# A change to a kernel

A Trainium2 kernel in Tile. Each change is traced through the code before it is run; then its result is given, and at the end why.

## The inputs

From the reference program:

~~~python
D_MODEL = 1024
BATCH = 1
SEQ = 1024
DEPTH = 2
DEC_BATCH = 1
DEC_SEQ = 32
PAST_LEN = 256
CHUNK = 64
N_MIXERS = 2
N_SGU_LAYERS = (DEPTH + 1) // 2
N_POOL_LAYERS = DEPTH // 2
D_SGU = 2 * D_MODEL
SGU_GROUPS = 8
SGU_GROUP_DIM = D_SGU // SGU_GROUPS
SGU_LEN = 128
POOL_WINDOWS = (2, 4, 8, 16)
POOL_GROUPS = len(POOL_WINDOWS)
POOL_GROUP_DIM = D_MODEL // POOL_GROUPS
POOL_MAX_W = max(POOL_WINDOWS)
POOL_STATE = POOL_MAX_W - 1
D_FF = 4 * D_MODEL
N_MOD = 6
EPS = 1e-6
kernel_name = "hybrid_sgu_pool_stream_encoder_step"
_drawn_inputs = setup_inputs
def setup_inputs(seed: int = 0) -> dict:
    key = jax.random.key(seed)
    ks = jax.random.split(key, 20)
    f32 = jnp.float32
    nrm = lambda k, shape, s=1.0: (jax.random.normal(k, shape, f32) * s)
    return {
        "x_prompt": nrm(ks[0], (BATCH, SEQ, D_MODEL)),
        "x_sample": nrm(ks[1], (DEC_BATCH, DEC_SEQ, D_MODEL)),
        "cache_pool": nrm(ks[2], (N_POOL_LAYERS, DEC_BATCH, POOL_STATE, D_MODEL)),
        "c_prompt": nrm(ks[3], (BATCH, D_MODEL)),
        "c_sample": nrm(ks[4], (DEC_BATCH, D_MODEL)),
        "g_norm": 1.0 + nrm(ks[5], (DEPTH, 4, D_MODEL), 0.05),
        "w_ada": nrm(ks[6], (DEPTH, D_MODEL, N_MOD * D_MODEL), 0.5 * D_MODEL ** -0.5),
        "b_ada": nrm(ks[7], (DEPTH, N_MOD * D_MODEL), 0.02),
        "sgu_w_in": nrm(ks[8], (N_SGU_LAYERS, D_MODEL, 2 * D_SGU), D_MODEL ** -0.5),
        "sgu_g_v": 1.0 + nrm(ks[9], (N_SGU_LAYERS, D_SGU), 0.05),
        "sgu_w_s": nrm(ks[10], (N_SGU_LAYERS, SGU_GROUPS, SGU_LEN, SGU_LEN), SGU_LEN ** -0.5),
        "sgu_b_s": 1.0 + nrm(ks[11], (N_SGU_LAYERS, SGU_GROUPS, SGU_LEN), 0.1),
        "sgu_w_out": nrm(ks[12], (N_SGU_LAYERS, D_SGU, D_MODEL), D_SGU ** -0.5),
        "pool_w_grp": nrm(ks[13], (N_POOL_LAYERS, POOL_GROUPS, POOL_GROUP_DIM, POOL_GROUP_DIM), POOL_GROUP_DIM ** -0.5),
        "pool_scale": 1.0 + nrm(ks[14], (N_POOL_LAYERS, D_MODEL), 0.1),
        "ffn_w_up": nrm(ks[15], (DEPTH, D_MODEL, D_FF), D_MODEL ** -0.5),
        "ffn_w_down": nrm(ks[16], (DEPTH, D_FF, D_MODEL), D_FF ** -0.5),
    }
def setup_inputs(seed=0):
    import zlib
    import numpy as np
    out = dict(_drawn_inputs(seed))
    spreads = {}
    factors = {}
    for name, (base, spread) in spreads.items():
        noise = np.random.default_rng([zlib.crc32(name.encode()), seed]).standard_normal(out[name].shape)
        drawn = base * np.exp(spread * noise) if base else spread * noise
        out[name] = __import__('jax').numpy.asarray(drawn.astype(out[name].dtype))
    for name, factor in factors.items():
        out[name] = (out[name] * factor).astype(out[name].dtype)
    return out
~~~

## The kernel

This version passes the check below. Parts that the changes do not touch are left out, as marked.

~~~python
from collections import deque
from contextlib import ExitStack
import concourse.bass as bass
import concourse.tile as tile
from concourse import mybir
from concourse.masks import make_identity
from concourse._compat import with_exitstack
F32 = mybir.dt.float32
F32R = mybir.dt.float32r
AF = mybir.ActivationFunctionType
ALU = mybir.AluOpType
AX = mybir.AxisListType
P = 128
D = 1024
KB = D // P
SEQ = 1024
DEC = 32
SGU = 2048
FF = 4096
EPS = 1e-6
HALO = 16
NV = 2
TILES = [(0, 384, 0), (384, 384, 0), (768, 256, DEC)]
NT = len(TILES)
W_SLOTS = 16
RAW_SLOTS = 3
WINDOWS = (2, 4, 8, 16)
@with_exitstack
def tile_stream_encoder_step(
# ... lines 30 to 38 left out
    b_ada,
    sgu_w_in,
    sgu_g_v,
    sgu_w_s,
    sgu_b_s,
    sgu_w_out,
    pool_w_grp,
    pool_scale,
# ... lines 47 to 51 left out
    state_sgu_sample,
    state_pool_sample,
):
    nc = tc.nc
    act = nc.scalar.activation
    mm = nc.tensor.matmul
    time = {"pe": 0.0, "dve": 0.0}
    def tick(us):
        time["pe"] += us
        time["dve"] = max(time["dve"], time["pe"] - 3.0)
    def on_dve(op, fixed, rate):
        def run(out, *args, **kw):
            n = 1
            for k in out.shape[1:]:
                n *= k
            time["dve"] += fixed + n / rate
            return op(out, *args, **kw)
        return run
    tt = on_dve(nc.vector.tensor_tensor, 0.16, 930.0)
    stt = on_dve(nc.vector.scalar_tensor_tensor, 0.16, 840.0)
    ts = on_dve(nc.vector.tensor_scalar, 0.1, 930.0)
    def pool(name, **kw):
        return ctx.enter_context(tc.tile_pool(name=name, bufs=1, reuse_waits="tile", **kw))
    const = pool("const")
    work = pool("work")
    psum = pool("psum", space=bass.MemoryType.PSUM)
    dram = pool("dram", space=bass.MemoryType.DRAM)
    ncol = [p + s for _, p, s in TILES]
    segs = [
        [(0, p, 0)] + ([(p, s, 1)] if s else []) for _, p, s in TILES
    ]
    hh = [None] * NT
    hl = [None] * NT
    hs = const.tile([P, KB, 2 * DEC], F32R, name="hs")
    acc = [const.tile([P, KB, HALO + n], F32, name=f"acc{t}") for t, n in enumerate(ncol)]
    xd = [dram.tile([P, KB, n], F32, name=f"xd{t}") for t, n in enumerate(ncol)]
    vd = dram.tile([SEQ + DEC, SGU], F32, name="vd")
    LAST = [(0, 0, P), (P, 0, P), (ncol[-1] - P, P - DEC, DEC)]
    xtd = dram.tile([P, len(LAST), D], F32, name="xtd")
    ident = const.tile([P, P], F32, name="ident")
    make_identity(nc, ident)
    onesr = const.tile([P, P], F32R, name="ones")
    one = work.tile([P, 384], F32, tag="c", bufs=3, name="one")
    nc.vector.memset(one[:, :P], 1.0)
    nc.vector.tensor_copy(onesr, one[:, :P])
    ones = onesr.bitcast(F32)
    pick = const.tile([P, 64], F32, name="pick")
    nc.vector.memset(pick, 0.0)
    nc.vector.memset(pick[:, 31:32], 1.0)
    inv = const.tile([P, 16], F32, name="inv")
    epsT = const.tile([P, 1], F32, name="eps")
    nc.vector.memset(epsT, EPS * D / P)
    eps1 = const.tile([P, 1], F32, name="eps1")
    nc.vector.memset(eps1, EPS)
    for i in range(16):
        nc.vector.memset(inv[:, i : i + 1], 1.0 / (i + 1))
    def A(t, kb, c0=0, w=None):
        w = ncol[t] - c0 if w is None else w
        return acc[t][:, kb, HALO + c0 : HALO + c0 + w]
    def room(part, t, name, dtype=F32):
        return work.tile([P, KB, ncol[t]], dtype, tag=f"h{part}{t}", bufs=1, name=name)
    def ps_up(name):
        return psum.tile([P, 512], F32, tag="pu", bufs=2, name=name)
    def ps_dn(name):
        return psum.tile([P, 512], F32, tag="pd", bufs=3, name=name)
    def ps_ms(name):
        return psum.tile([P, 512], F32, tag="pm", bufs=3, name=name)
    def t_m(name):
        return work.tile([P, 384], F32, tag="m", bufs=3, name=name)
    def t_c(name):
        return work.tile([P, 384], F32, tag="c", bufs=3, name=name)
    def t_st(name):
        return work.tile([P, 4], F32, tag="st", bufs=6, name=name)
    def t_x(name, shape):
        return work.tile(shape, F32, tag="x3", bufs=3, name=name)
    def t_raw(name):
        return work.tile([P, 1024], F32, tag="raw", bufs=RAW_SLOTS, name=name)
# ... lines 129 to 139 left out
    for i, parts in enumerate(rows):
        n = sum(k for _, k in parts)
        raw = t_m(f"row{i}")
        at = 0
# ... lines 144 to 152 left out
        v = const.tile([P, n], F32, name=f"vec{i}")
        nc.vector.tensor_copy(v, pt[:, :n])
        vecs.append(v)
        if i == 2:
            csil = const.tile([P, KB, NV], F32, name="csil")
            nc.vector.tensor_copy(csil, pt[:, 64:80].rearrange("p (v k) -> p k v", v=NV))
            csil32 = work.tile([P, NV, 256], F32, tag="aa", bufs=1, name="csil32").rearrange(
# ... lines 160 to 167 left out
    def g_of(l, f):
        return gT[:, (l * 4 + f) * 8 : (l * 4 + f) * 8 + 8]
    ssx = const.tile([P, 9], F32, name="ssx")
    nc.vector.memset(ssx, 1.0)
    mod = const.tile([P, 2, 48, NV], F32, name="mod")
    coef = const.tile([P, 2, 4, NV, 8], F32, name="coef")
    stream = []
    witem = {}
    def add_w(key, ap, shape):
        stream.append(("w", key, ap, shape))
    def add_ada(l, j):
        sl, q = j // 2, j % 2
        stream.append(
            (
                "ada",
                (l, sl, q),
                w_ada[l][q * 512 : (q + 1) * 512, sl * 256 : (sl + 1) * 256].rearrange(
                    "(k p) f -> p k f", p=P
                ),
                (4, 256),
            )
        )
    def add_x(b):
        if b < 8:
            ap = x_prompt[0, b * P : (b + 1) * P, :]
        else:
            ap = x_sample[0]
        stream.append(("x", b, ap, None))
    def v_item(p, q):
        return (
            ("v", p, q),
            sgu_w_in[0][q * 256 : (q + 1) * 256, SGU + p * 512 : SGU + (p + 1) * 512].rearrange(
                "(k p) f -> p k f", p=P
            ),
            (2, 512),
        )
    def w_vpiece(p):
        for q in range(4):
            add_w(*v_item(p, q))
    def w_group(g):
        for k in range(2):
            f = 2 * g + k
            add_w(
                ("u", g, k),
                sgu_w_in[0][:, f * P : (f + 1) * P].rearrange("(k p) f -> p k f", p=P),
                (8, P),
            )
        for q in range(2):
            add_w(
                ("o", g, q),
                sgu_w_out[0][g * 256 : (g + 1) * 256, q * 512 : (q + 1) * 512].rearrange(
                    "(k p) d -> p k d", p=P
                ),
                (2, 512),
            )
    def w_chunk(n):
        l, c, _ = passes[n]
        for j in range(4):
            f = 4 * c + j
            add_w(
                ("up", n, j),
                ffn_w_up[l][:, f * P : (f + 1) * P].rearrange("(k p) f -> p k f", p=P),
                (8, P),
            )
        for q in range(4):
            add_w(
                ("dn", n, q),
                ffn_w_down[l][c * 512 : (c + 1) * 512, q * 256 : (q + 1) * 256].rearrange(
                    "(j p) d -> p j d", p=P
                ),
                (4, 256),
            )
    every = list(range(NT))
    passes = [(0, c, every) for c in range(6)]
    passes += [(0, c, [t]) for t in every for c in (6, 7)]
    passes += [(1, c, [t]) for t in every for c in (0, 1)]
    passes += [(1, c, every) for c in range(2, 8)]
    rest = []
    def some_ada(n):
        for _ in range(min(n, len(rest))):
            add_ada(*rest.pop(0))
    for b in range(3):
        add_x(b)
    for q in range(4):
        if q == 3:
            for b in range(3, 6):
# ... lines 254 to 256 left out
        for p in range(2):
            add_w(*v_item(p, q))
    first_ada = len(stream)
    for b in range(6, 9):
        add_x(b)
    rest += [(0, j) for j in range(16, 48)]
    some_ada(10)
    for p in range(2, 4):
        w_vpiece(p)
        some_ada(8)
    for g in range(8):
        w_group(g)
        if g > 0:
            some_ada(2)
    some_ada(99)
    rest += [(1, j) for j in (*range(8, 16), *range(8), *range(16, 48))]
    for n in range(len(passes)):
        w_chunk(n)
        if n > 0:
            some_ada(10)
    some_ada(99)
    worder = [s[1] for s in stream if s[0] == "w"]
    wpos = {k: i for i, k in enumerate(worder)}
    wdone = set()
    raws = {}
    loads = {}
    state = {"issued": 0, "next": 0, "raw": 0}
    deferred = []
    def in_raw(k):
        return not (stream[k][0] == "ada" and k < first_ada)
    def issue():
        while state["issued"] < len(stream):
            k = state["issued"]
            kind, key, ap, shape = stream[k]
            if in_raw(k):
                if state["raw"] == RAW_SLOTS:
# ... lines 293 to 295 left out
            else:
                r = work.tile([P, 1024], F32, tag="W", bufs=W_SLOTS, name=f"raw{k}")
            if kind == "x":
                nr = P if key < 8 else DEC
                i = nc.sync.dma_start(r[:nr, :], ap)
            else:
                i = nc.sync.dma_start(r.rearrange("p (a b) -> p a b", a=shape[0]), ap)
            raws[k] = r
            loads[key] = i.ins
            state["issued"] += 1
    def do_w(key, r):
        wh = work.tile([P, 1024], F32R, tag="W", bufs=W_SLOTS, name="wh_" + "_".join(map(str, key)))
        wl = work.tile([P, 1024], F32R, tag="W", bufs=W_SLOTS, name="wl_" + "_".join(map(str, key)))
        act(out=wh, in_=r, func=AF.Copy)
        tt(out=wl, in0=r, in1=wh.bitcast(F32), op=ALU.subtract)
        witem[key] = (wh, wl)
# ... lines 312 to 318 left out
        slot = {1: (0, 0), 2: (1, 1), 4: (2, 2), 5: (3, 3)}.get(which)
# ... lines 320 to 348 left out
        def fold():
            pb = ps_ms(f"adat{l}_{sl}")
            for h in range(2):
                nc.tensor.transpose(pb[:, h * P : (h + 1) * P], s[:, h * P : (h + 1) * P], ident)
            red = t_st(f"adar{l}_{sl}")
            nc.vector.tensor_reduce(
                out=red.rearrange("p (h m) -> p h m", h=2),
                in_=pb[:, :256].rearrange("p (h c m) -> p h m c", h=2, c=4)[:, :, 0:NV, :],
                op=ALU.add,
                axis=AX.X,
            )
            ada_finish(l, sl, red.rearrange("p (s h m) -> p s h m", s=1, h=2))
        deferred.append(fold)
    def do_ada(l, sl, q, r):
        if q == 0:
            ada_acc[0] = work.tile([P, NV, 256], F32, tag="aa", bufs=1, name=f"aa{l}_{sl}")
        aa = ada_acc[0]
# ... lines 366 to 395 left out
            def fold2():
                pb = ps_ms(f"adat{l}_{sl}")
                nc.tensor.transpose(pb[:, :P], s[:, :P], ident)
                ada_finish(
                    l,
                    sl - 3,
                    pb[:, :P].rearrange("p (v h m) -> p m h v", v=NV, h=2)[:, 0:4],
                )
            deferred.append(fold2)
        deferred.append(fold)
    def run_deferred():
        for _ in range(len(deferred)):
            deferred.pop(0)()
# ... lines 409 to 419 left out
        for half in range(2):
# ... lines 421 to 430 left out
    def stream_ready():
        k = state["next"]
        if k >= len(stream):
            return False
        if stream[k][0] == "w":
            i = wpos[stream[k][1]] - W_SLOTS // 2
            return i < 0 or worder[i] in wdone
        return True
    def stream_step():
        k = state["next"]
        kind, key, ap, shape = stream[k]
        issue()
        run_deferred()
        r = raws.pop(k)
        if kind == "w":
            do_w(key, r)
        elif kind == "ada":
            (do_ada_pe if k < first_ada else do_ada)(*key, r)
        else:
            do_x(key, r)
        state["next"] += 1
        if in_raw(k):
            state["raw"] -= 1
        issue()
    def need_w(key):
        while key not in witem:
            assert stream_ready(), key
            stream_step()
        return witem[key]
    def need_ada(l, which):
        k = max(i for i, s in enumerate(stream) if s[0] == "ada" and s[1] == (l, which * 4 + 3, 1))
        while state["next"] <= k:
            assert stream_ready()
            stream_step()
        run_deferred()
        run_deferred()
    def w_finish(key):
        wdone.add(key)
    fillers = deque()
    sticky = []
    turn = [0]
    gates = {}
    def pull(force=False):
        def open_(f):
            return force or gates.get(f[0], 0.0) <= time["pe"]
        if sticky:
            f = sticky[-1]
            if not open_(f):
                return False
            sticky.pop()
        else:
            ready = [f for f in list(fillers)[:2] if open_(f)]
            if not ready:
                return False
            turn[0] += 1
            f = ready[-1 if turn[0] % 3 == 2 else 0]
        try:
            step = next(f[1])
        except StopIteration:
            fillers.remove(f)
            return True
        if step is True:
            sticky.append(f)
        elif step is not False:
            gates[f[0]] = max(time["pe"], time["dve"]) + step
        return True
    def weave(streams=1):
        if streams:
            n = 0
            run_deferred()
            while n < streams and stream_ready():
                stream_step()
                n += 1
        while time["dve"] < time["pe"] and fillers:
            if not pull():
                break
    def finish(tag):
        while any(f[0] == tag for f in fillers):
            pull(True)
    def spread(t, ss, tag, out, dg):
        npr, nsm = TILES[t][1], TILES[t][2]
        blk = [(c * P, P) for c in range(npr // P)] + ([(npr, nsm)] if nsm else [])
        nb = len(blk)
        ms, r0, q = t_st(f"ms_{tag}"), t_st(f"r0_{tag}"), t_st(f"q_{tag}")
        ts(ms[:, :nb], ss[:, :nb], 1.0 / D, EPS, op0=ALU.mult, op1=ALU.add)
        act(out=r0[:, :nb], in_=ms[:, :nb], func=AF.Sqrt)
        nc.vector.reciprocal(out=r0[:, :nb], in_=r0[:, :nb])
        tt(out=q[:, :nb], in0=r0[:, :nb], in1=r0[:, :nb], op=ALU.mult)
        stt(out=q[:, :nb], in0=q[:, :nb], scalar=-0.5, in1=ms[:, :nb], op0=ALU.mult, op1=ALU.mult)
# ... lines 520 to 528 left out
    class Stat:
        def __init__(self, t, tag, split=True):
            self.t, self.tag, self.n, self.split = t, tag, ncol[t], split
        def square(self, k, src=None):
            if k == 0:
                self.sq = room("l", self.t, f"sq_{self.tag}")
            sq = self.sq
            w = 1 if src is None else 2
            act(
                out=sq[:, k, :] if w == 1 else sq[:, k : k + 2, :],
                in_=A(self.t, k) if w == 1 else src,
                func=AF.Square,
            )
            if w == 1:
                for j in [k - 1] if k < 7 else [6, 7]:
                    if j > 0:
                        tt(out=sq[:, 0, :], in0=sq[:, 0, :], in1=sq[:, j, :], op=ALU.add)
            else:
                for j in [k - 2] if k < 6 else [4, 6]:
                    if j > 0:
                        tt(out=sq[:, 0:2, :], in0=sq[:, 0:2, :], in1=sq[:, j : j + 2, :], op=ALU.add)
                if k == 6:
                    tt(out=sq[:, 0, :], in0=sq[:, 0, :], in1=sq[:, 1, :], op=ALU.add)
            if k + w == KB and self.split:
                self.parts = [
                    work.tile([P, 384], F32R, tag=g, bufs=3, name=f"s{g}_{self.tag}") for g in "cm"
                ]
                a, b = (x[:, : self.n] for x in self.parts)
                act(out=a, in_=sq[:, 0, :], func=AF.Identity, bias=epsT)
                stt(
                    out=b,
                    in0=sq[:, 0, :],
                    scalar=epsT,
                    in1=a.bitcast(F32),
                    op0=ALU.add,
                    op1=ALU.subtract,
                )
        def finish(self, out):
            n = self.n
            yield 1.2
            pn = ps_ms(f"pn_{self.tag}")
            for i, x in enumerate(self.parts):
                mm(pn[:, :n], onesr, x[:, :n], start=i == 0, stop=i == 1)
            tick(0.4)
            q = t_m(f"q_{self.tag}")[:, :n]
            r = work.tile([P, 384], F32, tag="rr", bufs=2, name=f"r_{self.tag}")[:, :n]
            act(out=r, in_=pn[:, :n], func=AF.Abs_reciprocal_sqrt, scale=1.0 / D)
            act(out=q, in_=r, func=AF.Square)
            yield 2.5
            stt(out=q, in0=pn[:, :n], scalar=-0.5 / D, in1=q, op0=ALU.mult, op1=ALU.mult)
            stt(out=r, in0=q, scalar=1.5, in1=r, op0=ALU.add, op1=ALU.mult)
            out.append(r)
            yield False
# ... lines 582 to 585 left out
        def load(k2):
            xos[k2] = t_x(f"xo_{tag}_{k2}", [P, 2, n])
            nc.sync.dma_start(xos[k2], xd[t][:, 2 * k2 : 2 * k2 + 2, :])
# ... lines 589 to 592 left out
        for half in range(2):
# ... lines 594 to 616 left out
    def modulate(st, l, cf, sh, keep=False):
        t = st.t
        got = []
        yield from st.finish(got)
        yield from apply(t, l, cf, sh, got[0])
    def apply(t, l, cf, sh, r, keep=False):
        hh[t] = room("h", t, f"hh{l}_{cf}_{t}", F32R)
        hl[t] = room("l", t, f"hl{l}_{cf}_{t}", F32R)
        for k in range(KB):
            for c0, w, v in segs[t]:
# ... lines 627 to 638 left out
                stt(
                    out=hl[t][:, k, c0 : c0 + w],
                    in0=a,
                    scalar=b,
                    in1=hh[t][:, k, c0 : c0 + w].bitcast(F32),
                    op0=ALU.add,
                    op1=ALU.subtract,
                )
            yield False
    def first_norm(t):
        n = ncol[t]
        nb = 3
        cp = t_c(f"r_h0_{t}")
        got = []
        yield from spread(t, ssx[:, 3 * t : 3 * t + nb], f"h0_{t}", got, cp)
        act(out=cp[:, :n], in_=got[0][:, :n], func=AF.Copy)
        yield "statistics"
        yield from apply(t, 0, 0, 0, cp, keep=True)
    def products(ps, n, terms):
        last = len(terms) - 1
        tick(3 * len(terms) * (0.004 + n / 2265.0))
        for i, (wh, wl, rh, rl) in enumerate(terms):
            mm(ps[:, :n], wh, rh, start=i == 0, stop=False)
            mm(ps[:, :n], wh, rl, start=False, stop=False)
            mm(ps[:, :n], wl, rh, start=False, stop=i == last)
    ssqv = const.tile([P, 9, 4], F32, name="ssqv")
    nc.vector.memset(ssqv, 1.0)
    def v_mm(ps, p, b, ks):
        if b < 8:
            t, c0, m = min(b // 3, 2), (b - 3 * min(b // 3, 2)) * P, P
        else:
            t, c0, m = 2, 256, DEC
        for k in ks:
            wh, wl = need_w(("v", p, k // 2))
            o = (k % 2) * 512
            if b == 8:
                a = hs[:, k, :]
                tick(0.46)
                mm(ps[: 2 * m, :], a, wh[:, o : o + 512], start=k == 0, stop=False)
                mm(ps[: 2 * m, :], a, wl[:, o : o + 512], start=False, stop=k == KB - 1)
                if k % 2 == 1:
                    w_finish(("v", p, k // 2))
                continue
            tick(0.69)
            a_h = hh[t][:, k, c0 : c0 + m]
            a_l = hl[t][:, k, c0 : c0 + m]
            mm(ps[:m, :], a_h, wh[:, o : o + 512], start=k == 0, stop=False)
            mm(ps[:m, :], a_h, wl[:, o : o + 512], start=False, stop=False)
            mm(ps[:m, :], a_l, wh[:, o : o + 512], start=False, stop=k == KB - 1)
    def v_end(ps, p, b):
        m = P if b < 8 else DEC
        vt = t_x(f"vt{p}_{b}", [P, 512])
        z = ps
        if b == 8:
            act(out=vt[:m, :], in_=ps[m : 2 * m, :], func=AF.Copy)
            tt(out=vt[:m, :], in0=vt[:m, :], in1=ps[:m, :], op=ALU.add)
            z = vt
        act(out=vt[:m, :], in_=z[:m, :], func=AF.Gelu_apprx_tanh)
        act(out=ps[:m, :], in_=vt[:m, :], func=AF.Square, accum_out=ssqv[:m, b, p : p + 1])
        nc.sync.dma_start(vd[b * P : b * P + m, p * 512 : (p + 1) * 512], vt[:m, :])
    def statistics(h):
        while next(h) != "statistics":
            pass
    def stream_to(kind, key):
        k = max(i for i, s in enumerate(stream) if s[0] == kind and s[1] == key)
        while state["next"] <= k:
            stream_step()
        run_deferred()
    early = [(0, 0), (0, 1), (0, 2), (1, 0), (1, 1)]
    early_ps = [(ps_dn if i < 3 else ps_up)(f"pv{p}_{b}") for i, (p, b) in enumerate(early)]
    h0, h1, h2 = (first_norm(t) for t in range(NT))
    stream_to("x", 2)
    statistics(h0)
    stream_to("ada", (0, 0, 1))
    for q in range(4):
        stream_to("w", ("v", 0, q))
        next(h0)
        stream_to("w", ("v", 1, q))
        next(h0)
        if q < 2:
            stream_to("ada", (0, q + 1, 1))
# ... lines 720 to 726 left out
        for ps, (p, b) in zip(early_ps, early):
            v_mm(ps, p, b, (2 * q, 2 * q + 1))
    for h in (h0, h1):
        for _ in h:
            pass
    for ps, (p, b) in zip(early_ps, early):
        v_end(ps, p, b)
    for _ in h2:
        pass
    nc.vector.tensor_copy(hs[:, :, 0:DEC], hh[NT - 1][:, :, 256 : 256 + DEC])
    nc.vector.tensor_copy(hs[:, :, DEC:], hl[NT - 1][:, :, 256 : 256 + DEC])
    rv = const.tile([P, 9], F32, name="rv")
    rms = const.tile([P, 9, 2], F32, name="rms")
    def v_rms(t):
        c = slice(3 * t, 3 * t + 3)
        x, m, q = rv[:, c], rms[:, c, 0], rms[:, c, 1]
        nc.vector.tensor_reduce(out=x, in_=ssqv[:, c, :], op=ALU.add, axis=AX.X)
        ts(m, x, 1.0 / SGU, EPS, op0=ALU.mult, op1=ALU.add)
        act(out=x, in_=m, func=AF.Sqrt)
        nc.vector.reciprocal(out=x, in_=x)
        tt(out=q, in0=x, in1=x, op=ALU.mult)
        stt(out=q, in0=q, scalar=-0.5, in1=m, op0=ALU.mult, op1=ALU.mult)
        stt(out=x, in0=q, scalar=1.5, in1=x, op0=ALU.add, op1=ALU.mult)
# ... lines 750 to 752 left out
    for p, b in v_order:
        ps = ps_dn(f"pv{p}_{b}")
        v_mm(ps, p, b, range(KB))
        v_end(ps, p, b)
        if p == 2 and b < NT:
            with tc.issue_after(loads[("v", 2, 3)]):
                nc.sync.dma_start(xd[b], acc[b][:, :, HALO:])
        if p == 3 and b % 3 == 2:
            v_rms(b // 3)
        weave()
    def sgu_state():
        for q in range(4):
            vs = t_x(f"vst{q}", [P, 512])
            nc.sync.dma_start(vs[:DEC, :], vd[SEQ : SEQ + DEC, q * 512 : (q + 1) * 512])
            gb = t_x(f"gvb{q}", [P, 512])
            nc.sync.dma_start(
                gb[:DEC, :], sgu_g_v[0, q * 512 : (q + 1) * 512].partition_broadcast(DEC)
            )
            stt(
                out=vs[:DEC, :],
                in0=vs[:DEC, :],
                scalar=rv[:DEC, 8:9],
                in1=gb[:DEC, :],
                op0=ALU.mult,
                op1=ALU.mult,
            )
            nc.sync.dma_start(state_sgu_sample[0, 0, :, q * 512 : (q + 1) * 512], vs[:DEC, :])
            yield False
    fillers.append(("state", sgu_state()))
    pending = []
    def flush():
        while pending:
            pending.pop(0)()
    def t_hid(kind, name):
        return work.tile([P, 384], F32R, tag="h" + kind, bufs=5 if kind == "h" else 4, name=name)
    def split(dst_hi, dst_lo, src, n):
        act(out=dst_hi[:, :n], in_=src[:, :n], func=AF.Copy)
        tt(out=dst_lo[:, :n], in0=src[:, :n], in1=dst_hi[:, :n].bitcast(F32), op=ALU.subtract)
    def accumulate(t, d, ps, first):
        n = ncol[t]
        if first:
            act(out=A(t, d), in_=ps[:, :n], func=AF.Copy)
        else:
            tt(out=A(t, d), in0=A(t, d), in1=ps[:, :n], op=ALU.add)
    def up_terms(wkey, t):
        wh, wl = need_w(wkey)
        return [
            (wh[:, k * P : (k + 1) * P], wl[:, k * P : (k + 1) * P], hh[t][:, k, :], hl[t][:, k, :])
            for k in range(KB)
        ]
    sgu_stack = ExitStack()
    sgu = sgu_stack.enter_context(tc.tile_pool(name="sgu", bufs=1, reuse_waits="tile"))
    def sgu_group(g):
        raw = sgu.tile([P, P], F32, tag="ws", bufs=1, name=f"ws{g}")
        nc.sync.dma_start(raw, sgu_w_s[0, g])
        bb = sgu.tile([P, P], F32, tag="bs", bufs=2, name=f"bs{g}")
        nc.sync.dma_start(bb, sgu_b_s[0, g].partition_broadcast(P))
        pt = ps_ms(f"wsT{g}")
        nc.tensor.transpose(pt[:, :P], raw, ident)
        wt = sgu.tile([P, P], F32, tag="wt", bufs=2, name=f"wt{g}")
        nc.vector.tensor_copy(wt, pt[:, :P])
        nc.vector.memset(wt[64:P, 0:64], 0.0)
        return wt, bb
    def sgu_item(g, t, wt, bb, after):
        n = ncol[t]
        col0, npr, nsm = TILES[t]
        nch = npr // P
        vl = t_x(f"vl{g}_{t}", [P, 3, 256])
        nc.sync.dma_start(
            vl[:, :nch, :],
            vd[col0 : col0 + npr, g * 256 : (g + 1) * 256].rearrange("(c p) d -> p c d", p=P),
        )
        if nsm:
            nc.sync.dma_start(vl[:nsm, nch, :], vd[SEQ : SEQ + nsm, g * 256 : (g + 1) * 256])
        wr = t_m(f"wr{g}_{t}")
        for c in range(nch):
            b = col0 // P + c
            ts(wr[:, c * P : (c + 1) * P], wt, rv[:, b : b + 1], None, op0=ALU.mult)
        if nsm:
            ts(wr[:nsm, npr : npr + nsm], wt[:nsm, :nsm], rv[:nsm, 8:9], None, op0=ALU.mult)
        hid = []
        def up(k):
            f = 2 * g + k
            ps = ps_up(f"pu{g}_{t}_{k}")
            products(ps, n, up_terms(("u", g, k), t))
            if t == NT - 1:
                w_finish(("u", g, k))
            u = t_m(f"u{g}_{t}_{k}")
            act(out=u[:, :n], in_=ps[:, :n], func=AF.Gelu_apprx_tanh)
            sp = ps_up(f"psp{g}_{t}_{k}")
            tick(0.24 * nch + 0.2)
            for c in range(nch):
                mm(
                    sp[:, c * P : (c + 1) * P],
                    vl[:, c, k * P : (k + 1) * P],
                    wr[:, c * P : (c + 1) * P],
                    start=True,
                    stop=True,
                )
            if nsm:
                mm(
                    sp[:, npr : npr + nsm],
                    vl[:nsm, nch, k * P : (k + 1) * P],
                    wr[:nsm, npr : npr + nsm],
                    start=True,
                    stop=True,
                )
            s = t_m(f"s{g}_{t}_{k}")
            stt(
                out=s[:, :npr].rearrange("p (c j) -> p c j", j=P),
                in0=sp[:, :npr].rearrange("p (c j) -> p c j", j=P),
                scalar=gvT[:, f : f + 1],
                in1=bb.unsqueeze(1).broadcast_to([P, nch, P]),
                op0=ALU.mult,
                op1=ALU.add,
            )
            if nsm:
                stt(
                    out=s[:, npr : npr + nsm],
                    in0=sp[:, npr : npr + nsm],
                    scalar=gvT[:, f : f + 1],
                    in1=bb[:, :nsm],
                    op0=ALU.mult,
                    op1=ALU.add,
                )
            tt(out=s[:, :n], in0=s[:, :n], in1=u[:, :n], op=ALU.mult)
            a, b = t_hid("h", f"ush{g}_{t}_{k}"), t_hid("l", f"usl{g}_{t}_{k}")
            split(a, b, s, n)
            hid.append((a, b))
        def down():
            for d in range(KB):
                ps = ps_dn(f"po{g}_{t}_{d}")
                wh, wl = need_w(("o", g, d // 4))
                terms = []
                for k in range(2):
                    o = k * 512 + (d % 4) * P
                    a, b = hid[k]
                    terms.append((wh[:, o : o + P], wl[:, o : o + P], a[:, :n], b[:, :n]))
                products(ps, n, terms)
                accumulate(t, d, ps, g == 0)
                if d == 0 and after is not None:
                    st = Stat(t, f"rs_{t}")
                if after is not None:
                    st.square(d)
                if t == NT - 1 and d % 4 == 3:
                    w_finish(("o", g, d // 4))
                weave(d % 2)
            if after is not None:
                after(st)
        up(0)
        weave()
        flush()
        up(1)
        weave()
        pending.append(down)
    def ffn_item(p, t, after):
        l, c, tiles = passes[p]
        last = t == tiles[-1]
        n = ncol[t]
        hid = []
        def up(j):
            ps = ps_up(f"pf{l}_{c}_{t}_{j}")
            products(ps, n, up_terms(("up", p, j), t))
            if last:
                w_finish(("up", p, j))
            r = t_m(f"r{l}_{c}_{t}_{j}")
            act(out=r[:, :n], in_=ps[:, :n], func=AF.Relu)
            a, b = t_hid("h", f"fh{l}_{c}_{t}_{j}"), t_hid("l", f"fl{l}_{c}_{t}_{j}")
            act(out=r[:, :n], in_=r[:, :n], func=AF.Square)
            split(a, b, r, n)
            hid.append((a, b))
        def down():
            for d in range(KB):
                ps = ps_dn(f"pg{l}_{c}_{t}_{d}")
                wh, wl = need_w(("dn", p, d // 2))
                terms = []
                for j in range(4):
                    o = j * 256 + (d % 2) * P
                    a, b = hid[j]
                    terms.append((wh[:, o : o + P], wl[:, o : o + P], a[:, :n], b[:, :n]))
                products(ps, n, terms)
                accumulate(t, d, ps, c == 0)
                if d == 0 and after is not None:
                    st = Stat(t, f"rf{l}_{t}", l == 0 or t < NT - 1)
                if after is not None:
                    st.square(d)
                    if l == 1 and t == NT - 1:
                        scale_last(d)
                        if d > 0:
                            turn_last(d - 1)
                if last and d % 2 == 1:
                    w_finish(("dn", p, d // 2))
                weave(d % 2)
            if after is not None:
                after(st)
        for j in range(4):
            up(j)
            weave()
            if j == 0:
                flush()
        pending.append(down)
    last_ps = {}
    def scale_last(d):
        t = NT - 1
        if d == 0:
            last_ps["x"] = room("h", 0, "xlast").rearrange("p k n -> p (k n)").rearrange(
                "p (b d) -> p b d", d=D
            )
            for i, (_, r0, nr) in enumerate(LAST):
                nc.sync.dma_start(last_ps["x"][r0 : r0 + nr, i, :], xtd[r0 : r0 + nr, i, :])
        for c0, w, v in segs[t]:
            a = A(t, d, c0, w)
            act(out=a, in_=a, func=AF.Copy, scale=coef[:, 1, 3, v, d : d + 1])
    def turn_last(d):
        half = d // 4
        for i, (c0, _, _) in enumerate(LAST):
            if d % 4 == 0:
                take = ps_up if half == 0 and i < 2 else (ps_ms if half == 0 or i < 2 else ps_dn)
                last_ps[(i, half)] = take(f"yT{i}_{half}")
            nc.tensor.transpose(
                last_ps[(i, half)][:, (d % 4) * P : (d % 4 + 1) * P], A(NT - 1, d, c0, P), ident
            )
    def mix_to_ffn(st, l):
        t = st.t
        out = []
        need_ada(l, 2)
        yield from residual(st, l, 1, f"r1_{l}_{t}", out)
        if l == 1 and t == NT - 1:
            yield 0.5
            for i, (c0, r0, nr) in enumerate(LAST):
                for half in range(2):
                    pt = ps_ms(f"xt{i}_{half}")
                    tick(0.5)
                    for k in range(4):
                        nc.tensor.transpose(
                            pt[:, k * P : (k + 1) * P], A(t, 4 * half + k, c0, P), ident
                        )
                    xt = t_x(f"xt{i}_{half}", [P, 512])
                    act(out=xt[r0 : r0 + nr, :], in_=pt[r0 : r0 + nr, :], func=AF.Copy)
                    d = slice(half * 512, half * 512 + 512)
                    nc.sync.dma_start(xtd[r0 : r0 + nr, i, d], xt[r0 : r0 + nr, :])
                    yield False
        need_ada(l, 4)
        yield from modulate(out[0], l, 2, 3)
    def to_ffn0(st):
        fillers.append((f"ffn0_{st.t}", mix_to_ffn(st, 0)))
    groups = {}
    u_order = [(g, t) for g in range(6) for t in range(NT)]
    u_order += [(g, t) for t in range(NT) for g in (6, 7)]
    for g, t in u_order:
        if t == 0:
            groups[g] = sgu_group(g)
        sgu_item(g, t, *groups[g], to_ffn0 if g == 7 else None)
    sgu_stack.close()
    late = pool("late")
    pool_ext = {}
    def to_pool(st):
        t = st.t
        n = ncol[t]
        npr, nsm = TILES[t][1], TILES[t][2]
        def run():
            need_ada(0, 5)
# ... lines 1015 to 1019 left out
            r = got[0]
            if nsm:
                ext = t_m("ext")
                pool_ext["e"] = ext.rearrange("p (k c) -> p k c", k=KB)
                for half in range(2):
                    cr = t_x(f"cache{half}", [P, 512])
                    nc.sync.dma_start(cr[:15, :], cache_pool[0, 0, :, half * 512 : (half + 1) * 512])
                    pt = ps_ms(f"cacheT{half}")
                    for i in range(4):
# ... lines 1029 to 1031 left out
                        )
                    nc.vector.tensor_copy(
                        pool_ext["e"][:, half * 4 : half * 4 + 4, 1:16],
                        pt[:, :64].rearrange("p (a b) -> p a b", a=4)[:, :, 0:15],
                    )
                nc.vector.memset(pool_ext["e"][:, :, 0:1], 0.0)
                yield False
            for k in range(KB):
# ... lines 1040 to 1128 left out
            for g in range(4):
                yield 0.5
                tick(8 * (0.01 + n / 1220.0))
                if g % 2 == 0:
                    wg = work.tile([P, 2, 256], F32, tag="aa", bufs=1, name=f"wg{t}_{g}")
                else:
                    wg = late.tile([P, 2, 256], F32, tag="wg", bufs=1, name=f"wg{t}_{g}")
                nc.sync.dma_start(wg, pool_w_grp[0, g].rearrange("(k p) d -> p k d", p=P))
                pss = []
                for e in range(2):
                    ps = ps_dn(f"pp{t}_{g}_{e}")
                    for k in range(2):
                        mm(ps[:, :n], wg[:, k, e * P : (e + 1) * P], A(t, 2 * g + k), start=k == 0, stop=k == 1)
                    pss.append(ps)
                for e in range(2):
                    d = 2 * g + e
                    act(out=A(t, d), in_=pss[e][:, :n], func=AF.Copy, scale=pscale[:, d : d + 1])
                    sp.square(d)
            yield from mix_to_ffn(sp, 1)
        fillers.append((f"ffn1_{t}", run()))
    def run_ffn(l, after):
        for p, (pl, c, tiles) in enumerate(passes):
            if pl != l:
                continue
            for t in tiles:
                if c == 0:
                    finish(f"ffn{l}_{t}")
                ffn_item(p, t, after if c == 7 else None)
    run_ffn(0, to_pool)
    def to_out(st):
        t = st.t
        col0, npr, nsm = TILES[t]
        blocks = [
            (c * P, P, y_prompt[0, col0 + c * P : col0 + (c + 1) * P, :]) for c in range(npr // P)
        ]
        if nsm:
            blocks.append((npr, nsm, y_sample[0]))
        def last():
            turn_last(KB - 1)
            pn = ps_dn("pn_last")
            nb = len(LAST)
            for i, (c0, _, _) in enumerate(LAST):
                mm(
                    pn[:, 2 * i : 2 * i + 2],
# ... lines 1173 to 1179 left out
            act(out=r, in_=sums, func=AF.Abs_reciprocal_sqrt, bias=eps1, scale=1.0 / D)
            ts(ms, sums, 1.0 / D, EPS, op0=ALU.mult, op1=ALU.add)
            tt(out=q, in0=r, in1=r, op=ALU.mult)
            stt(out=q, in0=q, scalar=-0.5, in1=ms, op0=ALU.mult, op1=ALU.mult)
            stt(out=r, in0=q, scalar=1.5, in1=r, op0=ALU.add, op1=ALU.mult)
            xt = last_ps["x"]
            dsts = [dst for _, _, dst in blocks]
            for i, (_, r0, nr) in enumerate(LAST):
                rows = slice(r0, r0 + nr)
                for half in range(2):
                    d = slice(half * 512, half * 512 + 512)
# ... lines 1191 to 1200 left out
        def run():
            need_ada(1, 5)
            if t == NT - 1:
                yield from last()
                return
            yield from residual(st, 1, 3, f"r2_1_{t}", [], store=False, stat=False)
            yield 0.5
            for c0, w, dst in blocks:
                tick(1.0)
                yo = t_raw(f"yo{t}_{c0}")
                for half in range(2):
                    pt = ps_ms(f"yT{t}_{c0}_{half}")
                    for i in range(4):
                        nc.tensor.transpose(pt[:w, i * P : (i + 1) * P], A(t, half * 4 + i, c0, w), ident)
                    act(out=yo[:w, half * 512 : (half + 1) * 512], in_=pt[:w, :], func=AF.Copy)
                nc.sync.dma_start(dst, yo[:w, :])
                yield False
# ... lines 1218 to 1222 left out
_INS = [
# ... lines 1224 to 1227 left out
_OUTS = [
# ... lines 1229 to 1234 left out
def kernel(**inputs):
# ... lines 1236 to 1244 left out
    for name in _INS:
        a = _np.ascontiguousarray(inputs[name])
        arrays[f"in_{name}_dram"] = a
        args.append(
            nc.dram_tensor(
# ... lines 1250 to 1252 left out
    for i, (shape, dtype) in enumerate(_OUTS):
        dt = _mybir.dt.from_np(_np.dtype(dtype))
        args.append(nc.dram_tensor(f"out_{i}_dram", shape, dt, kind="ExternalOutput").ap())
# ... lines 1256 to 1260 left out
~~~

## The check

Each version is built for the chip and then run in the instruction-level simulator with its race detector on. The run must end, and the outputs must be finite and agree with the reference within bounds. A version can fail by a data race, a semaphore race, a deadlock, NaN or inf, wrong values, a read of memory that it has not written, or a refusal by the build. The simulator fills memory that was never written with NaN and refuses most reads of bytes that still belong to an earlier tile. Tile gives a tile its slot at its first write; tiles of one tag take their slots in the order in which the code first writes them, while other ready work may be reordered; a deadlock over slots is found when the kernel is built.

## Change 1, to the kernel above

~~~diff
--- before.py
+++ after.py
@@ -58,7 +58,7 @@
     time = {"pe": 0.0, "dve": 0.0}
     def tick(us):
         time["pe"] += us
-        time["dve"] = max(time["dve"], time["pe"] - 3.0)
+        time["dve"] = max(time["dve"], time["pe"] - 4.0)
     def on_dve(op, fixed, rate):
         def run(out, *args, **kw):
             n = 1
@@ -82,7 +82,6 @@
     ]
     hh = [None] * NT
     hl = [None] * NT
-    hs = const.tile([P, KB, 2 * DEC], F32R, name="hs")
     acc = [const.tile([P, KB, HALO + n], F32, name=f"acc{t}") for t, n in enumerate(ncol)]
     xd = [dram.tile([P, KB, n], F32, name=f"xd{t}") for t, n in enumerate(ncol)]
     vd = dram.tile([SEQ + DEC, SGU], F32, name="vd")
@@ -204,22 +203,24 @@
     def w_vpiece(p):
         for q in range(4):
             add_w(*v_item(p, q))
-    def w_group(g):
-        for k in range(2):
-            f = 2 * g + k
-            add_w(
-                ("u", g, k),
-                sgu_w_in[0][:, f * P : (f + 1) * P].rearrange("(k p) f -> p k f", p=P),
-                (8, P),
-            )
+    def w_groups(gs):
+        for g in gs:
+            for k in range(2):
+                f = 2 * g + k
+                add_w(
+                    ("u", g, k),
+                    sgu_w_in[0][:, f * P : (f + 1) * P].rearrange("(k p) f -> p k f", p=P),
+                    (8, P),
+                )
         for q in range(2):
-            add_w(
-                ("o", g, q),
-                sgu_w_out[0][g * 256 : (g + 1) * 256, q * 512 : (q + 1) * 512].rearrange(
-                    "(k p) d -> p k d", p=P
-                ),
-                (2, 512),
-            )
+            for g in gs:
+                add_w(
+                    ("o", g, q),
+                    sgu_w_out[0][g * 256 : (g + 1) * 256, q * 512 : (q + 1) * 512].rearrange(
+                        "(k p) d -> p k d", p=P
+                    ),
+                    (2, 512),
+                )
     def w_chunk(n):
         l, c, _ = passes[n]
         for j in range(4):
@@ -238,10 +239,11 @@
                 (4, 256),
             )
     every = list(range(NT))
-    passes = [(0, c, every) for c in range(6)]
-    passes += [(0, c, [t]) for t in every for c in (6, 7)]
-    passes += [(1, c, [t]) for t in every for c in (0, 1)]
-    passes += [(1, c, every) for c in range(2, 8)]
+    passes = [(0, c, [t]) for t in every for c in (0, 1)]
+    passes += [(0, c, every) for c in range(2, 5)]
+    passes += [(0, c, [t]) for t in every for c in (5, 6, 7)]
+    passes += [(1, c, [t]) for t in every for c in (0, 1, 2)]
+    passes += [(1, c, every) for c in range(3, 8)]
     rest = []
     def some_ada(n):
         for _ in range(min(n, len(rest))):
@@ -264,16 +266,17 @@
     for p in range(2, 4):
         w_vpiece(p)
         some_ada(8)
-    for g in range(8):
-        w_group(g)
-        if g > 0:
-            some_ada(2)
-    some_ada(99)
     rest += [(1, j) for j in (*range(8, 16), *range(8), *range(16, 48))]
+    groups = [(g, g + 1) for g in range(0, 8, 2)]
+    for i, gs in enumerate(groups):
+        w_groups(gs)
+        if i < 3:
+            some_ada((0, 12, 12)[i])
+    wide = [n for n, (l, _, tiles) in enumerate(passes) if len(tiles) > 1]
     for n in range(len(passes)):
         w_chunk(n)
-        if n > 0:
-            some_ada(10)
+        if n in wide:
+            some_ada(9 if passes[n][0] == 0 else 2)
     some_ada(99)
     worder = [s[1] for s in stream if s[0] == "w"]
     wpos = {k: i for i, k in enumerate(worder)}
@@ -468,7 +471,6 @@
         wdone.add(key)
     fillers = deque()
     sticky = []
-    turn = [0]
     gates = {}
     def pull(force=False):
         def open_(f):
@@ -479,11 +481,9 @@
                 return False
             sticky.pop()
         else:
-            ready = [f for f in list(fillers)[:2] if open_(f)]
-            if not ready:
+            f = next((f for f in list(fillers)[:2] if open_(f)), None)
+            if f is None:
                 return False
-            turn[0] += 1
-            f = ready[-1 if turn[0] % 3 == 2 else 0]
         try:
             step = next(f[1])
         except StopIteration:
@@ -672,7 +672,7 @@
             wh, wl = need_w(("v", p, k // 2))
             o = (k % 2) * 512
             if b == 8:
-                a = hs[:, k, :]
+                a = hs[k // 4][:, k % 4, :]
                 tick(0.46)
                 mm(ps[: 2 * m, :], a, wh[:, o : o + 512], start=k == 0, stop=False)
                 mm(ps[: 2 * m, :], a, wl[:, o : o + 512], start=False, stop=k == KB - 1)
@@ -733,8 +733,15 @@
         v_end(ps, p, b)
     for _ in h2:
         pass
-    nc.vector.tensor_copy(hs[:, :, 0:DEC], hh[NT - 1][:, :, 256 : 256 + DEC])
-    nc.vector.tensor_copy(hs[:, :, DEC:], hl[NT - 1][:, :, 256 : 256 + DEC])
+    hs = []
+    for half in range(2):
+        x = work.tile([P, 384], F32R, tag="rr", bufs=2, name=f"hs{half}")[:, : 8 * DEC].rearrange(
+            "p (k n) -> p k n", k=4
+        )
+        ks = slice(4 * half, 4 * half + 4)
+        nc.vector.tensor_copy(x[:, :, 0:DEC], hh[NT - 1][:, ks, 256 : 256 + DEC])
+        nc.vector.tensor_copy(x[:, :, DEC:], hl[NT - 1][:, ks, 256 : 256 + DEC])
+        hs.append(x)
     rv = const.tile([P, 9], F32, name="rv")
     rms = const.tile([P, 9, 2], F32, name="rms")
     def v_rms(t):
@@ -784,7 +791,7 @@
         while pending:
             pending.pop(0)()
     def t_hid(kind, name):
-        return work.tile([P, 384], F32R, tag="h" + kind, bufs=5 if kind == "h" else 4, name=name)
+        return work.tile([P, 384], F32R, tag="h" + kind, bufs=5, name=name)
     def split(dst_hi, dst_lo, src, n):
         act(out=dst_hi[:, :n], in_=src[:, :n], func=AF.Copy)
         tt(out=dst_lo[:, :n], in0=src[:, :n], in1=dst_hi[:, :n].bitcast(F32), op=ALU.subtract)
@@ -805,34 +812,42 @@
     def sgu_group(g):
         raw = sgu.tile([P, P], F32, tag="ws", bufs=1, name=f"ws{g}")
         nc.sync.dma_start(raw, sgu_w_s[0, g])
-        bb = sgu.tile([P, P], F32, tag="bs", bufs=2, name=f"bs{g}")
+        bb = sgu.tile([P, P], F32, tag="bs", bufs=3, name=f"bs{g}")
         nc.sync.dma_start(bb, sgu_b_s[0, g].partition_broadcast(P))
         pt = ps_ms(f"wsT{g}")
         nc.tensor.transpose(pt[:, :P], raw, ident)
-        wt = sgu.tile([P, P], F32, tag="wt", bufs=2, name=f"wt{g}")
+        wt = sgu.tile([P, P], F32, tag="wt", bufs=3, name=f"wt{g}")
         nc.vector.tensor_copy(wt, pt[:, :P])
         nc.vector.memset(wt[64:P, 0:64], 0.0)
         return wt, bb
-    def sgu_item(g, t, wt, bb, after):
+    def sgu_item(gs, t, mix, after):
         n = ncol[t]
         col0, npr, nsm = TILES[t]
         nch = npr // P
-        vl = t_x(f"vl{g}_{t}", [P, 3, 256])
-        nc.sync.dma_start(
-            vl[:, :nch, :],
-            vd[col0 : col0 + npr, g * 256 : (g + 1) * 256].rearrange("(c p) d -> p c d", p=P),
-        )
-        if nsm:
-            nc.sync.dma_start(vl[:nsm, nch, :], vd[SEQ : SEQ + nsm, g * 256 : (g + 1) * 256])
-        wr = t_m(f"wr{g}_{t}")
-        for c in range(nch):
-            b = col0 // P + c
-            ts(wr[:, c * P : (c + 1) * P], wt, rv[:, b : b + 1], None, op0=ALU.mult)
-        if nsm:
-            ts(wr[:nsm, npr : npr + nsm], wt[:nsm, :nsm], rv[:nsm, 8:9], None, op0=ALU.mult)
         hid = []
-        def up(k):
+        vls, wrs = {}, {}
+        def inputs(g):
+            wt, _ = mix[g]
+            vl = vls[g] = t_x(f"vl{g}_{t}", [P, 3, 256])
+            nc.sync.dma_start(
+                vl[:, :nch, :],
+                vd[col0 : col0 + npr, g * 256 : (g + 1) * 256].rearrange("(c p) d -> p c d", p=P),
+            )
+            if nsm:
+                nc.sync.dma_start(
+                    vl[:nsm, nch, :], vd[SEQ : SEQ + nsm, g * 256 : (g + 1) * 256]
+                )
+            wr = wrs[g] = t_m(f"wr{g}_{t}")
+            for c in range(nch):
+                b = col0 // P + c
+                ts(wr[:, c * P : (c + 1) * P], wt, rv[:, b : b + 1], None, op0=ALU.mult)
+            if nsm:
+                ts(wr[:nsm, npr : npr + nsm], wt[:nsm, :nsm], rv[:nsm, 8:9], None, op0=ALU.mult)
+        def up(g, k):
             f = 2 * g + k
+            if k == 0:
+                inputs(g)
+            vl, wr, bb = vls[g], wrs[g], mix[g][1]
             ps = ps_up(f"pu{g}_{t}_{k}")
             products(ps, n, up_terms(("u", g, k), t))
             if t == NT - 1:
@@ -881,29 +896,29 @@
             hid.append((a, b))
         def down():
             for d in range(KB):
-                ps = ps_dn(f"po{g}_{t}_{d}")
-                wh, wl = need_w(("o", g, d // 4))
+                ps = ps_dn(f"po{gs[0]}_{t}_{d}")
                 terms = []
-                for k in range(2):
-                    o = k * 512 + (d % 4) * P
-                    a, b = hid[k]
+                for j, (a, b) in enumerate(hid):
+                    wh, wl = need_w(("o", gs[j // 2], d // 4))
+                    o = (j % 2) * 512 + (d % 4) * P
                     terms.append((wh[:, o : o + P], wl[:, o : o + P], a[:, :n], b[:, :n]))
                 products(ps, n, terms)
-                accumulate(t, d, ps, g == 0)
+                accumulate(t, d, ps, gs[0] == 0)
                 if d == 0 and after is not None:
                     st = Stat(t, f"rs_{t}")
                 if after is not None:
                     st.square(d)
                 if t == NT - 1 and d % 4 == 3:
-                    w_finish(("o", g, d // 4))
+                    for g in gs:
+                        w_finish(("o", g, d // 4))
                 weave(d % 2)
             if after is not None:
                 after(st)
-        up(0)
-        weave()
-        flush()
-        up(1)
-        weave()
+        for j in range(4):
+            up(gs[j // 2], j % 2)
+            weave()
+            if j == 0:
+                flush()
         pending.append(down)
     def ffn_item(p, t, after):
         l, c, tiles = passes[p]
@@ -996,13 +1011,10 @@
         yield from modulate(out[0], l, 2, 3)
     def to_ffn0(st):
         fillers.append((f"ffn0_{st.t}", mix_to_ffn(st, 0)))
-    groups = {}
-    u_order = [(g, t) for g in range(6) for t in range(NT)]
-    u_order += [(g, t) for t in range(NT) for g in (6, 7)]
-    for g, t in u_order:
-        if t == 0:
-            groups[g] = sgu_group(g)
-        sgu_item(g, t, *groups[g], to_ffn0 if g == 7 else None)
+    for gs in groups:
+        mix = {g: sgu_group(g) for g in gs}
+        for t in range(NT):
+            sgu_item(gs, t, mix, to_ffn0 if gs == groups[-1] else None)
     sgu_stack.close()
     late = pool("late")
     pool_ext = {}
@@ -1152,6 +1164,7 @@
                 continue
             for t in tiles:
                 if c == 0:
+                    flush()
                     finish(f"ffn{l}_{t}")
                 ffn_item(p, t, after if c == 7 else None)
     run_ffn(0, to_pool)
~~~

### Trace

1. The diff, in order.
 - `tick`: the DVE lag goes from 3.0 to 4.0. This is build-time pacing only.
 - `hs`: leaves `const`. It becomes two `rr` tiles (bufs=2), and `v_mm` indexes `hs[k // 4][:, k % 4, :]`.
 - `w_group` becomes `w_groups(gs)`: four `u` items, then four `o` items per pair.
 - `passes`: new order. Single-tile passes cover c=0,1 and 5,6,7 of layer 0 and c=0,1,2 of layer 1.
 - Ada placement: 0, 12, 12 after the pairs, 9 after each wide layer-0 pass, 2 after each wide layer-1 pass.
 - `pull`: takes the first open filler, and `turn` goes.
 - `t_hid`: tag `hl` has 5 bufs instead of 4. `bs` and `wt` have 3 instead of 2.
 - `sgu_item`: works on a pair, with four `up` calls, and `down` sums four hidden pairs.
 - `run_ffn`: `flush()` before `finish` when c == 0.

2. `hs`. Each half is `[:, : 8 * DEC]` = 256 columns of 384, viewed as 4 x 64. The copies write columns 0:32 and 32:64 from `hh` and `hl`, k 0..3 and then 4..7. For k=7 the matmul reads `hs[1][:, 3, :]`, shape [128, 64], for `ps[:64, :]`. `early` holds only b of 0, 1 and 2, so no call reads `hs` before it exists. Both `rr` slots stay taken until (3, 8). The next printed `rr` tile is in `Stat.finish`, which first runs after the last pair. This closes.

3. Space. `hs` frees 8*64*4 = 2048 bytes per partition, and `hl` adds 384*4 = 1536. During the sgu phase `bs` and `wt` add 512 each. The net is +512 bytes during sgu and -512 afterwards. The full total depends on left-out lines (such as the row counts of `vecs`), so it cannot be formed; the growth is small.

4. Weight ring for the pairs. Do more than 8 items stay live? The `v` items are 0..15, pair 0 is 16..23 and pair 3 is 40..47. Item 24, `("u",2,0)`, needs item 16, which is finished in t=2's `up`. Item 28, `("o",2,0)`, needs item 20, finished at d=3 of the flushed down. That flush comes at j == 0 of pair 1, t=0, before this pair's first down. In `down`, d=0..3 asks for o(g,0) then o(g+1,0), which is the stream order. This closes.

5. Hidden tiles. A pair holds four h and four l tiles until its down, and the next `up(0)` makes a fifth before `flush()`. Bufs are 5 and 5, so this fits. `vl` and `wr` of g+1 are made at j=2, after all uses of g's, and `m` still serves wr, u and s. `bs` and `wt` have two live of three. This closes.

6. Ring for the passes. Indices: 0..5 single, 6..8 wide (layer 0, c=2,3,4), 9..17 single (c=5,6,7), 18..26 single (layer 1, c=0,1,2), 27..31 wide. Pass 0's item 48 needs item 40, done. Pass 0's `dn` item 52 needs item 44, done by the new `flush()`. Pass 1's item 56 needs item 48, finished in pass 0. This closes for weights.

7. Ada counts. `rest` starts with 32 entries (0, 16..47). 10 + 8 + 8 = 26 leave, so 6 remain. Layer 1 adds 48, making 54. Pairs 1 and 2 take 24, so 30 remain. Layer 1 has then given 18 entries: 8..15, 0..7, 16, 17. The wide layer-0 passes take 9 each:
 - after chunk 6: j = 18..26
 - after chunk 7: j = 27..35
 - after chunk 8: j = 36..44
 
 Three remain: 45 and 46 after chunk 27, 47 after chunk 28.

8. Are these placed before their `need_ada`? `need_ada(1, 4)` wants sl 19, q 1, which is j=39, after chunk 8. `need_ada(1, 5)` wants j=47 and is called after pass 31's downs begin. `need_ada(0, 5)` wants (0, 47), after pair 1. No assertion trips here.

9. Does an odd cut matter? `sl, q = j // 2, j % 2` makes j=26 (sl 13, q 0) and j=44 (sl 22, q 0) first halves. `do_ada` has `if q == 0: ada_acc[0] = work.tile([P, NV, 256], F32, tag="aa", bufs=1, ...)` and then `aa = ada_acc[0]` for both halves. The body is partly left out, but the tile made at q=0 is the one q=1 takes up again. For j=26 the second half comes after chunk 7, and nothing printed takes `aa` between them.

10. For j=44 the second half, j=45, stands after the weights of chunk 27. Who takes tag `aa` between? The pool filler does: `if g % 2 == 0: wg = work.tile([P, 2, 256], F32, tag="aa", bufs=1, name=f"wg{t}_{g}")`, for g=0 and g=2 of every tile. The old placement used 10, 8, 2 and 10, all even, so no pair was cut there.

11. Trace order. Pass 9 needs its `up` weights, which lie behind j=44 in the serial stream, so `aa1_22` is allocated by pass 9. Tile 0's pool filler is appended by the down of pass 11, and `finish("ffn1_0")` completes it before pass 18. Chunk 27's first weight needs the item 8 earlier, the first of chunk 26, to be in `wdone`; that comes during pass 26, after `finish("ffn1_2")` before pass 24. All six `wg` tiles of even g are therefore first written in code between the two halves of `aa1_22`.

12. Could the scheduler run j=45 early to free the slot? First writes keep code order within a tag, so `wg0_0` waits for the only `aa` slot, and the slot is freed only after all accessors of `aa1_22`, the q=1 ones included. The q=1 work reads a `raw` tile, loaded after chunk 27's loads through `RAW_SLOTS` = 3. Those raw slots free only once `do_w` has written chunk 27's weights into tag `W`. With 16 slots for 8 items, those writes wait for chunk 26's weights to be released by their matmuls. Chunk 26 is (1, 2, [2]), whose `up` reads `hh[2]` from `mix_to_ffn(sp, 1)`. That follows the pool matmuls on `wg2_0` and `wg2_2`, which stand behind `wg0_0` in the same one-slot tag. The cycle is closed: wg0_0 → aa1_22's q=1 → raw → W → chunk 26 → wg2_0 → wg0_0.

13. Remaining places. `flush()` before `finish` empties `pending` earlier, and no filler calls `flush`, so nothing re-enters. In `pull`, the sticky path is unchanged, and forced pulls always drain the first filler, so `finish` ends. The pool's halo handling is left out, so its order against the new `pull` cannot be checked here.

14. Weighing. The new `hs`, the pair ring and the hidden tiles close. The odd ada counts leave one accumulator half-finished across the whole pool phase in a one-slot tag that the pool weights share, and the dependency ring holds on every schedule. The left-out part of `do_ada` leaves a small doubt. The forecast is a slot deadlock found when the kernel is built.

Verdict before the run: it deadlocks (chance of passing: 6 in 100).

### Result

The version deadlocked.

~~~text
DeadlockException: Deadlock detected!
Tile wg0_3_13299 (needed by I-13300, InstDMACopy from kernel.py::1148) is waiting for a slot of tag 'wg' of pool 'late' (bufs=1); all of that tag's slots are held by wg0_1_12934.
Tile wg0_0_12876 (needed by I-12877, InstDMACopy from kernel.py::1148) is waiting for a slot of tag 'aa' of pool 'work' (bufs=1); all of that tag's slots are held by aa1_22_10385.
Tile fh0_6_2_1_13149 (needed by I-13152, InstActivation from kernel.py::796) is waiting for a slot of tag 'hh' of pool 'work' (bufs=5); all of that tag's slots are held by fh0_5_2_0_12584, fh0_5_2_1_12789, fh0_5_2_2_12827, fh0_5_2_3_12865, fh0_6_2_0_12923.
Tile wh_up_17_0_13154 (needed by I-13156, InstActivation from kernel.py::312) is waiting for a slot of tag 'W' of pool 'work' (bufs=16); all of that tag's slots are held by wh_dn_15_0_12632, wh_dn_15_1_12672, wh_dn_15_2_12713, wh_dn_15_3_12756, wh_dn_16_0_12988, wh_dn_16_1_13025, wh_dn_16_2_13082, wh_dn_16_3_13116, wl_dn_15_0_12633, wl_dn_15_1_12673, wl_dn_15_2_12714, wl_dn_15_3_12757, wl_dn_16_0_12989, wl_dn_16_1_13026, wl_dn_16_2_13083, wl_dn_16_3_13117.
Tile raw289_13158 (needed by I-13159, InstDMACopy from kernel.py::305) is waiting for a slot of tag 'raw' of pool 'work' (bufs=3); all of that tag's slots are held by raw286_13029, raw287_13086, raw288_13120.
Tile r0_6_2_3_13234 (needed by I-13235, InstActivation from kernel.py::934) is waiting for a slot of tag 'm' of pool 'work' (bufs=3); all of that tag's slots are held by r0_6_2_1_13147, r0_6_2_2_13187, sm_r2_0_1x_13206.
Tile xo_r1_1_0_3_13548 (needed by I-13549, InstDMACopy from kernel.py::588) is waiting for a slot of tag 'x3' of pool 'work' (bufs=3); all of that tag's slots are held by xo_r1_1_0_0_13389, xo_r1_1_0_1_13391, xo_r1_1_0_2_13546.
If the tiles on a line above must be live at the same time, raise bufs= for their tag or give some of them another tag.
  line 1269, in kernel: with _tile.TileContext(nc) as tc:
~~~

## Trying a fix

Steps 10 to 12 hold: `wg0_0` waits for the one `aa` slot, held by `aa1_22`, whose second half lies behind chunk 27. The waits of `wh_up_17_0` for `W` and `raw289` for `raw` show the stream stalled. Even counts of `some_ada` must keep each pair together.

~~~diff
--- before.py
+++ after.py
@@ -277,5 +277,5 @@
         w_chunk(n)
         if n in wide:
-            some_ada(9 if passes[n][0] == 0 else 2)
+            some_ada(8 if passes[n][0] == 0 else 2)
     some_ada(99)
     worder = [s[1] for s in stream if s[0] == "w"]
~~~

Thirty items remain: 8, 8 and 8 take j = 18..41 by chunk 8, and 2, 2 and 2 take 42..47 after chunks 27, 28 and 29. No pair is cut, and j = 39 still precedes `need_ada(1, 4)`. The three late accumulators are first written after all `wg` tiles. No tile grows. The risk is a second fault that the deadlock hid, perhaps in the left-out halo code under the new `pull`; that weighs less. Chance of passing: 84 in 100.

The patched version passed the check.

The run confirms that the deadlock is gone and that no second fault stood behind it for the check; the patched version was not run on a chip. The patch cures the fault for the check. Each wide layer-0 pass carries one item less, and three move behind chunks 27 to 29. "must" is too strong: another tag for the `wg` tiles of even g is another place, which no run tested.

## Why change 1 failed

The rule comes from the code and the message: an accumulator that two stream items share keeps its slot until the second has run. In a one-slot tag, both must therefore stand before the next tile of that tag in code order, unless the second can load without it. Before the change two things protected these lines: the counts were even, and layer 1's 48 entries had all left by chunk 5, before the first pool filler. Nothing in `some_ada` keeps a pair whole.

On a chip. The build stops while the instructions are being ordered, so no program exists and nothing reaches a chip.

The trace in hindsight. Steps 9 to 12 decided it, and they hold. The message shows the stall earlier than the end of step 12's ring, at `wh_up_17_0` rather than chunk 26; that ring still follows from the printed code.

Step 13 claims more than the code gives in "forced pulls always drain the first filler": `if sticky:` comes first and takes `sticky[-1]`, which may be the second of `list(fillers)[:2]`. Whether any filler yields True is not printed.

Step 2 is loose in "first runs after the last pair": the filler of tile 0 is appended when its down is flushed, in the last pair's item for tile 1, and the following `weave` calls may run it. That is still after every use of `hs`. Step 2's "until (3, 8)" rests on the left-out `v_order`, and steps 9 and 12 partly on the left-out body of `do_ada`. The space total of step 3 and the pool halo order cannot be recounted from the printed lines, but the patched version keeps both and passed.

To carry over. When a change redistributes a stream whose items share an accumulator in pairs, add up the counts at every cut. If a cut falls inside a pair, check whether another tile of the same one-slot tag is first written before the second half can load.
